# A change to a kernel

A Trainium2 kernel in Tile. Each change is traced through the code before it is run; then its result is given, and at the end why.

## The inputs

From the reference program:

~~~python
D_MODEL = 1024
BATCH = 1
SEQ = 1024
DEPTH = 2
GRID_W = 64
CTX_LEN = 256
CHUNK = 128
WINDOW = 128
HEAD_DIM = 64
N_GROUPS = 4
GROUP_WIDTH = D_MODEL // N_GROUPS
MIX_WIDTH = N_GROUPS * GROUP_WIDTH
N_HEADS = GROUP_WIDTH // HEAD_DIM
N_KV_HEADS = N_HEADS // 2
KV_WIDTH = N_KV_HEADS * HEAD_DIM
IN_SPLITS = (2 * GROUP_WIDTH, GROUP_WIDTH,
             GROUP_WIDTH, GROUP_WIDTH, GROUP_WIDTH, GROUP_WIDTH,
             GROUP_WIDTH, KV_WIDTH, KV_WIDTH, GROUP_WIDTH,
             GROUP_WIDTH, KV_WIDTH, KV_WIDTH, GROUP_WIDTH)
IN_WIDTH = 11 * GROUP_WIDTH + 4 * KV_WIDTH
ROPE_BASE = 10000.0
RMS_EPS = 1e-6
ATTN_SCALE = HEAD_DIM ** -0.5
NEG_INF = -1e30
kernel_name = 'hybrid_parallel_group_flow_block'
_drawn_inputs = setup_inputs
def setup_inputs(seed: int = 0) -> dict:
    key = jax.random.key(seed)
    ks = jax.random.split(key, 20)
    f32 = jnp.float32
    nrm = lambda k, shape, s: jax.random.normal(k, shape, f32) * s
    base_rate = jnp.asarray(np.log(-np.log(1.0 - 2.0 ** (-5.0 - np.arange(N_HEADS)))), f32)
    return {
        'x': nrm(ks[0], (BATCH, SEQ, D_MODEL), 1.0),
        'c': nrm(ks[1], (BATCH, D_MODEL), 1.0),
        'ctx': nrm(ks[2], (BATCH, CTX_LEN, D_MODEL), 1.0),
        'c_ctx': nrm(ks[3], (D_MODEL,), 1.0),
        'norm_gain': 1.0 + nrm(ks[4], (DEPTH, D_MODEL), 0.02),
        'w_mod': nrm(ks[5], (DEPTH, D_MODEL, 3 * D_MODEL), 0.5 * D_MODEL ** -0.5),
        'b_mod': nrm(ks[6], (DEPTH, 3 * D_MODEL), 0.01),
        'w_in': nrm(ks[7], (DEPTH, D_MODEL, IN_WIDTH), D_MODEL ** -0.5),
        'w_out': nrm(ks[8], (DEPTH, MIX_WIDTH, D_MODEL), MIX_WIDTH ** -0.5),
        'mlp_mix': nrm(ks[9], (DEPTH, N_HEADS, CHUNK, CHUNK), CHUNK ** -0.5),
        'mlp_bias': 1.0 + nrm(ks[10], (DEPTH, N_HEADS, CHUNK), 0.1),
        'ret_decay_fwd': base_rate + nrm(ks[11], (DEPTH, N_HEADS), 0.05),
        'ret_decay_bwd': base_rate + nrm(ks[12], (DEPTH, N_HEADS), 0.05),
        'ret_norm': 1.0 + nrm(ks[13], (DEPTH, N_HEADS, HEAD_DIM), 0.02),
        'attn_q_norm': 1.0 + nrm(ks[14], (DEPTH, HEAD_DIM), 0.02),
        'attn_k_norm': 1.0 + nrm(ks[15], (DEPTH, HEAD_DIM), 0.02),
        'swa_q_norm': 1.0 + nrm(ks[16], (DEPTH, HEAD_DIM), 0.02),
        'swa_k_norm': 1.0 + nrm(ks[17], (DEPTH, HEAD_DIM), 0.02),
        'swa_sink': nrm(ks[18], (DEPTH, N_HEADS), 0.5),
    }
def setup_inputs(seed=0):
    import zlib
    import numpy as np
    out = dict(_drawn_inputs(seed))
    spreads = {}
    factors = {'norm_gain': 8.0,
     'b_mod': 5.959,
     'mlp_bias': 5.8,
     'ret_norm': 52.703,
     'attn_q_norm': 8.0,
     'attn_k_norm': 8.0,
     'swa_q_norm': 8.0,
     'swa_k_norm': 8.0,
     'swa_sink': 8.0}
    for name, (base, spread) in spreads.items():
        noise = np.random.default_rng([zlib.crc32(name.encode()), seed]).standard_normal(out[name].shape)
        drawn = base * np.exp(spread * noise) if base else spread * noise
        out[name] = jnp.asarray(drawn.astype(out[name].dtype))
    for name, factor in factors.items():
        out[name] = (out[name] * factor).astype(out[name].dtype)
    return out
~~~

## The kernel

This version passes the check below. Parts that the changes do not touch are left out, as marked.

~~~python
import heapq
from collections import deque
from contextlib import ExitStack
import numpy as np
import concourse.bacc as bacc
import concourse.bass as bass
import concourse.tile as tile
from concourse import mybir
from concourse.bass_utils import run_bass_kernel_spmd
F32 = mybir.dt.float32
F32R = mybir.dt.float32r
BF16 = mybir.dt.bfloat16
F16 = mybir.dt.float16
# ... lines 14 to 18 left out
NT = 10
# ... lines 20 to 27 left out
        "M03", "M13", "P11", "F4", "B5", "N4", "P03", "S2", "W6", "P12", "W7", "P10", "L", "F5", "Z4", "M20", "M22", "P13", "M04", "M21", "B6",
        "B7", "M24", "M23", "S3", "F6", "M14", "P21", "F7", "M32", "K", "P22", "M30", "M31", "M34", "P20", "P23", "P04", "P30", "P31", "P14", "P32",
        "M33", "P24", "P33", "P34")
LOOK = 300.0
SAFE = 300.0
LAG = 2500.0
PM = 6
TERMS = ((0, 0), (0, 1), (1, 0))
CHUNKS = ((0, 4), (4, 4), (8, 2))
P_SCALE = 16384.0
P_LOG = float(np.log(P_SCALE))
QK_SCALE = 4096.0
GELU_C = 0.7978845608028654
LOWS = 7
# ... lines 42 to 48 stand in the diff
    for p in range(2):
        a, b = r(128 * p, 128 * p + 128), r(64 * p, 64 * p + 64)
        cols[f"C{p}"] = np.concatenate([1792 + a, 2048 + b, 2176 + b])
        cols[f"D{p}"] = np.concatenate([2560 + a, 2816 + b, 2944 + b])
        cols[f"ua{p}"] = np.concatenate([a, 512 + a])
        cols[f"Bb{p}"] = np.concatenate([768 + a, 1536 + a])
    return cols
def _constants():
    f = np.float32
    p = np.arange(128)
    parts = {}
    parts["ident"] = np.eye(128, dtype=f)
    sel = np.zeros((128, 2), f)
# ... lines 62 to 89 left out
class Clock:
    def __init__(self, nc):
        self.nc, self.at = nc, 0
        self.free = {"PE": 0.0, "Activation": 0.0, "DVE": 0.0, "Pool": 0.0, "SP": 0.0}
        self.dma = self.stall = 0.0
        self.tiles, self.first = {}, {}
# ... lines 96 to 119 left out
    def read(self):
        todo = self.nc.cur_bb.bb.instructions
        last = None
        for i in todo[self.at:]:
            outs = [k for k in map(self.key, i.outs) if k]
# ... lines 125 to 127 left out
            ins = [k for k in map(self.key, i.ins) if k]
# ... lines 129 to 155 left out
        self.at = len(todo)
# ... lines 157 to 160 left out
class Program:
    def __init__(self, nc, tc, A, es, dbg):
        self.tc, self.A = tc, A
        self.V, self.S, self.G, self.T, self.SP = dbg.get("engines", (nc.vector, nc.scalar, nc.gpsimd, nc.tensor, nc.sync))
        pool = lambda n, **k: es.enter_context(tc.tile_pool(name=n, bufs=1, **k))
        self.cp, self.wp, self.gp = pool("const"), pool("w"), pool("gen")
# ... lines 167 to 174 left out
        self.slots.update({tag: [] for tag in ATT})
        self.tags, self.ended = {}, []
        self.stored, self.made = set(), set()
        self.lc = [None] * DEPTH
        self.mods = [{} for _ in range(DEPTH)]
        self.ready = [-1] * NT
# ... lines 181 to 186 left out
    def e(self, what):
        return self.V if ENGINES[what] == "V" else self.G
    def nm(self, s):
        self.uid += 1
        return f"{s}_{self.uid}"
    def tile(self, pool, shape, dt, tag, n, bufs=1):
        bufs = BUFS.get(tag, ATT.get(tag, bufs))
        name = self.nm(n)
        t = pool.tile(list(shape), dt, tag=tag, name=name, bufs=bufs)
        if tag in self.slots:
            assert self.slots[tag], f"no room for {n} in {tag}"
            self.slots[tag].sort()
            self.clock.first[t.tensor.name] = self.slots[tag].pop(0)
            self.tags[t.tensor.name] = tag
        return t
    def done(self, *tiles):
        for t in tiles:
            self.ended.append(t.tensor.name)
    def ga(self, shape=(128, 512), dt=F32, n="ga"):
        return self.tile(self.gp, shape, dt, "ga", n)
    def gv(self, shape=(128, 512), dt=F32, n="gv"):
        return self.tile(self.gp, shape, dt, "gv", n)
    def gg(self, shape=(128, 512), dt=F32, n="gg"):
        return self.tile(self.gp, shape, dt, "gg", n)
    def gd(self, shape=(128, 512), dt=F32, n="gd"):
        return self.tile(self.gp, shape, dt, "gd", n)
    def sm(self, e, n="sm"):
        return self.tile(self.gp, (128, 8 if e == "g" else 16), F32, "sm" + e, n)
# ... lines 215 to 218 left out
    def read(self):
        end = self.clock.read()
        for n in self.ended:
            self.slots[self.tags.pop(n)].append(max(self.clock.tiles.get(n, (0, 0))))
# ... lines 223 to 227 left out
    def later(self, fn, need="", when=None, wait=0.0):
        self.seq += 1
        need = [(x.partition(":")[0], int(x.partition(":")[2] or 1)) for x in need.split()]
        step = [wait, self.seq, fn, need, when]
        if self.kids is None:
            self.read()
            step[0] += self.now
            heapq.heappush(self.due, step)
        else:
            self.kids.append(step)
# ... lines 238 to 338 left out
    def unit_a(self, W, pair, last=False, layer=None, tiles=(0, 1)):
# ... lines 340 to 352 left out
    def unit_b(self, W, b, ch, last=False):
# ... lines 354 to 364 left out
    def constants(self):
        A, V, S, SP, cp = self.A, self.V, self.S, self.SP, self.cp
        _, self.cw = _constants()
# ... lines 368 to 372 left out
        S.dma_start(out=cst[:, :self.first], in_=A["consts"][:, :self.first])
        C = lambda k: cst[:, cw[k][0]:cw[k][1]]
# ... lines 375 to 382 left out
        S.activation(cth, cc, AF.Tanh, scale=0.5)
# ... lines 384 to 396 left out
        self.SP.dma_start(out=self.cst[:, self.first:], in_=c[:, self.first:self.small])
# ... lines 398 to 407 left out
        self.SP.dma_start(out=cols, in_=self.A["cols"][l])
# ... lines 409 to 478 left out
    def norm_pair(self, l, pair, xr, ss, x):
        V, S, G = self.V, self.S, self.G
        m, c = self.mods[l], (0 if pair < 4 else 1)
        st = self.sm("v", "nss")
# ... lines 483 to 486 left out
        def scale(i):
            V.tensor_scalar(x[:, i, :], xr[:, i, :], r[:, i:i + 1], None, ALU.mult)
            if i == 0:
                self.later(lambda: scale(1))
            else:
                self.done(r)
                self.scaled += 1
                for q in range(4):
                    self.pe(lambda q=q: part(q))
# ... lines 496 to 505 left out
        def shift(q, pt):
            k0 = 2 * q
            hf = self.ga(n="hf")
            for k in range(2):
                S.activation(hf[:, 256 * k:256 * k + 256], pt[:, 256 * k:256 * k + 256], AF.Identity,
                             scale=m["A"][:, k0 + k, c:c + 1], bias=m["B"][:, k0 + k, c:c + 1])
            self.done(pt)
            self.later(lambda: split(q, hf))
        def split(q, hf):
# ... lines 515 to 519 left out
            quarters.append(q)
# ... lines 521 to 524 left out
        self.later(lambda: scale(0))
    def layer_consts(self, l):
        A, V, S, SP, cp = self.A, self.V, self.S, self.SP, self.cp
# ... lines 528 to 530 left out
        SP.dma_start(out=mr.rearrange("p (h j) -> p h j", h=4), in_=A["mix"][l].rearrange("h i j -> i h j"))
        lt = t((128, 410), "lconst")
        SP.dma_start(out=lt[:, 0:406], in_=A["lconst"][l])
        gains = {"C": lt[:, 0:192], "D": lt[:, 192:384]}
# ... lines 535 to 538 left out
    def layer_tables(self, l, gains, rn, lg, lq, sk, mr):
        V, S, cp, lc = self.V, self.S, self.cp, self.lc[l]
        t = lambda shape, n, tag=None: self.tile(cp, shape, F32, tag or n, n)
        for typ in "CD":
            gn, mx = gains[typ], t((128, 8), f"gmx{typ}")
# ... lines 544 to 550 left out
            lc["c"][typ] = (mx[:, 6:7], mx[:, 7:8])
# ... lines 552 to 560 left out
        S.activation(cd, lq, AF.Exp, scale=128.0)
# ... lines 562 to 565 left out
        self.made.add(("gain", l))
        def mix():
# ... lines 568 to 571 left out
            self.made.add(("mix", l))
        self.pe(mix)
    def decay_tables(self, l):
        V, S, lc = self.V, self.S, self.lc[l]
        tab = self.gd(n="tab")
        self.SP.dma_start(out=tab, in_=self.A["consts"][:, self.cw["da"][0]:self.cw["da"][0] + 512])
        da, db, rf, rb = (tab[:, 128 * i:128 * i + 128] for i in range(4))
        dec = lc["dec"] = self.tile(self.gp, (128, 4, 128), F32, "vf", "dec")
        qd = lc["qd"] = self.tile(self.ap, (128, 2, 2, 128), F32, "vh", "qd")
        lg, lq = lc["lg"], lc["lq"]
        def products(h):
            tb = self.gv(n="tb")
            V.tensor_scalar(tb[:, :128], db, lg[:, 4 + h:5 + h], None, ALU.mult)
            V.scalar_tensor_tensor(dec[:, h, :], da, lg[:, h:h + 1], tb[:, :128], ALU.mult, ALU.add)
# ... lines 586 to 590 left out
        def exps():
            S.activation(dec, dec, AF.Exp)
            for p in range(2):
                for fb in range(2):
                    S.activation(qd[:, p, fb, :], rf if fb == 0 else rb, AF.Exp, scale=lq[:, 2 * p + fb:2 * p + fb + 1])
            self.done(tab)
            self.made.add(("decay", l))
# ... lines 598 to 600 left out
    def order(self):
        return (0, 1) if self.last else (2, 0, 1)
    def branches(self, l):
        self.l, self.last = l, l == DEPTH - 1
        st = {}
        for gi, g in enumerate(GROUPS):
# ... lines 607 to 626 left out
            elif g == "Bv":
                self.later(lambda: self.decay_tables(l), "gd vf vh")
# ... lines 629 to 633 left out
        self.until(lambda: not self.jobs and all(len(self.slots[tag]) == n for tag, n in ATT.items()))
    def qkv_group(self, W, typ, p, start=False):
        V, S, G = self.V, self.S, self.G
        l = self.l
        inv = self.tile(self.gp, (128, 1), F32, f"inv{typ}{p}", "inv", 1)
        qk, vh, vf = None, None, None
        got, sent = set(), set()
        table = lambda: (("gain", l) in self.made)
        def begin(pair, ps, nh=3):
            self.later(lambda: first(pair, ps, nh), "ga:2", lambda: vf is not None or self.has("vf"))
# ... lines 644 to 651 left out
        def first(pair, ps, nh=3):
            nonlocal vf
            if vf is None:
                vf = self.tile(self.gp, (128, NT, 64), F32, "vf", "vf")
            w = 64 * nh
# ... lines 657 to 660 left out
            S.activation(vf[:, 2 * pair:2 * pair + 2, :], raw[:, :, w:w + 64], AF.Copy)
            got.add(pair)
            self.later(lambda: second(pair, ev, raw, sq, nh), "smv smg:2")
            if len(got) == 5:
                self.later(largest, "smv")
        def second(pair, ev, raw, sq, nh):
            ss = self.sm("v", "ss")
            V.reduce_sum(ss[:, 0:2 * nh].rearrange("p (t h) -> p t h", t=2), sq.rearrange("p t (h d) -> p t h d", d=64), axis=AX.X)
            r = self.rstd(ss[:, 0:2 * nh], 2 * nh, 1.0 / 64)
            self.done(sq, ss)
            self.later(lambda: third(pair, ev, raw, r, nh), "gv")
        def third(pair, ev, raw, r, nh):
            w = 64 * nh
            qn = self.gv((128, 2, w), n="qn")
            V.tensor_mul(qn.rearrange("p t (h d) -> p t h d", d=64), raw[:, :, 0:w].rearrange("p t (h d) -> p t h d", d=64),
                         r[:, 0:2 * nh].rearrange("p (t h) -> p t h", t=2).unsqueeze(3).to_broadcast([128, 2, nh, 64]))
            self.done(ev, r)
            self.later(lambda: gained(pair, qn, nh), "gg", lambda: ("gain", l) in self.made)
        def gained(pair, qn, nh):
            w = 64 * nh
            qg = self.gg((128, 2, w), n="qg")
            G.tensor_mul(qg, qn, self.lc[l]["gain"][typ][:, 192 - w:192].unsqueeze(1).to_broadcast([128, 2, w]))
# ... lines 683 to 685 left out
            else:
                self.later(lambda: sixth(pair, qg, nh), "st")
# ... lines 688 to 690 left out
        def fourth(pair, qg):
            sw = self.ga((128, 12, 2, 16), n="sw")
            qv = qg.rearrange("p t (a b f) -> p (t a) b f", b=2, f=16)
            for b in range(2):
                S.activation(sw[:, :, b, :], qv[:, :, 1 - b, :], AF.Copy)
            qr = self.gv((128, 2, 192), n="qr")
            turned_by(V, qr.rearrange("p t (h d) -> p t h d", d=64), qg.rearrange("p t (h d) -> p t h d", d=64), self.cos, pair)
            self.done(qg)
            self.later(lambda: fifth(pair, sw, qr), "gg")
        def fifth(pair, sw, qr):
            rt = self.gg((128, 2, 192), n="rt")
            turned_by(G, rt.rearrange("p t (h d) -> p t h d", d=64), sw.rearrange("p (t h a) b f -> p t h (a b f)", t=2, h=3), self.sin, pair)
            self.e("rope").tensor_add(qr, qr, rt)
# ... lines 704 to 733 stand in the diff
                self.later(queue)
        def largest():
            vm = self.sm("v", "vm")
            V.tensor_reduce(vm[:, 0:1], vf.rearrange("p t d -> p (t d)"), axis=AX.X, op=ALU.max, apply_absolute_value=True)
            self.pe(lambda: spread(vm))
        def spread(vm):
            pt = self.pm("vx")
            self.T.matmul(pt[:, 0:128], vm[:, 0:1].to_broadcast([128, 128]), self.ident, start=True, stop=True)
            self.done(vm)
            self.later(lambda: scales(pt), "smv")
        def scales(pt):
            vs = self.sm("v", "vs")
            V.reduce_max(vs[:, 2:3], pt[:, 0:128], axis=AX.X)
# ... lines 747 to 750 left out
            self.later(lambda: split(vs), "vh")
        def split(vs):
            t = self.tile(self.ap, (128, NT, 128), F16, "vh", "vh")
            S.activation(t[:, :, 0:64], vf, AF.Identity, scale=vs[:, 1:2], bias=self.zero)
            self.later(lambda: low(vs, t))
        def low(vs, t):
            nonlocal vh
            V.scalar_tensor_tensor(t[:, :, 64:128], vf, vs[:, 1:2], t[:, :, 0:64], ALU.mult, ALU.subtract)
            self.done(vf, vs)
            vh = t
        def queue():
            left = {"scores": 0, "values": 0}
            def over(what):
                left[what] -= 1
                if left[what] == 0:
                    self.done(qk if what == "scores" else vh)
            for ch in range(self.nchunks()):
                t0, n = CHUNKS[ch]
                box = {"left": 0, "over": over, "all": left}
                for t in range(t0, t0 + n):
                    self.attend(typ, p, qk, lambda: vh, inv, t, t0, n, box)
# ... lines 772 to 775 left out
        for pair in pairs:
# ... lines 777 to 781 left out
    def attend(self, typ, p, qk, vh, inv, t, t0, n, box):
        l = self.l
        if t >= NL:
            keys, masks = [8, 9], [None] * 2
        elif typ == "C":
            keys, masks = list(range(NT)), [None] * NT
        else:
            keys, masks = [8, 9, t], [None] * 3
            if t > 0:
                keys.insert(2, t - 1)
                masks.insert(2, 0)
            if t < NL - 1:
                keys.append(t + 1)
                masks.append(1)
        for heads in ([0], [1]) if len(keys) == NT else ([0, 1],):
            banks = -(-len(heads) * len(keys) // 4)
            box["left"] += 1
            for what in box["all"]:
                box["all"][what] += 1
            self.jobs.append(([("pm", banks)], lambda: self.flight < 3, lambda heads=heads: self.scores(typ, p, qk, vh, inv, t, t0, n, box, heads, keys, masks)))
    def scores(self, typ, p, qk, vh, inv, t, t0, n, box, heads, keys, masks):
        V, S, G, T, SP = self.V, self.S, self.G, self.T, self.SP
        l, lc, nk = self.l, self.lc[self.l], len(keys)
        nh, ws, w = len(heads), 128 * nk, 128 * nk * len(heads)
# ... lines 806 to 821 stand in the diff
            cn = lc["c"][typ][1]
            mx = self.sm("v", "mx")
            P = self.tile(self.ap, (128, 1280), F32, "P", "P")
            col = 4
            for s in range(nh):
                first, i = col, 0
                while i < nk:
                    o, m = s * nk + i, 1
                    mk = self.mask_of(masks, i, 1)
                    while i + m < nk and (o + m) % 4 and self.mask_of(masks, i, m + 1) is not None:
                        m += 1
                        mk = self.mask_of(masks, i, m)
                    c = 128 * (o % 4)
                    V.tensor_tensor_reduce(out=P[:, 128 * o:128 * (o + m)], in0=sp[o // 4][:, c:c + 128 * m], in1=mk,
                                           scale=1.0, scalar=-3e38, op0=ALU.add, op1=ALU.max, accum_out=mx[:, col:col + 1])
# ... lines 837 to 842 left out
                if typ == "C":
                    V.tensor_scalar(mx[:, s:s + 1], top, cn, P_LOG, ALU.mult, ALU.add)
                else:
                    V.tensor_scalar(mx[:, s:s + 1], top, cn, lc["nsink"][:, 2 * p + heads[s]:2 * p + heads[s] + 1], ALU.mult, ALU.min)
            if typ == "D":
                V.tensor_scalar(mx[:, 0:nh], mx[:, 0:nh], P_LOG, None, ALU.add)
            self.done(*sp)
            self.later(lambda: exp(P, mx), "", lambda: "sum" in box or self.has("sms"))
        def exp(P, mx):
            if "sum" not in box:
                box["sum"] = self.sm("s", "sum")
            for s, h in enumerate(heads):
                sv, col = box["sum"], 2 * (t - t0) + h
                S.activation(P[:, ws * s:ws * s + ws], P[:, ws * s:ws * s + ws], AF.Exp, scale=lc["c"][typ][0], bias=mx[:, s:s + 1], accum_out=sv[:, col:col + 1])
                if typ == "D":
                    S.activation(sv[:, 8 + col:9 + col], lc["sink"][:, 2 * p + h:2 * p + h + 1], AF.Exp, bias=mx[:, s:s + 1])
            self.done(mx)
            self.later(lambda: high(P), "HL")
        def high(P):
            HL = self.tile(self.ap, (128, 2560), F16, "HL", "HL")
            S.activation(HL[:, 0:w], P[:, 0:w], AF.Copy)
            self.later(lambda: low(P, HL), "PT")
        def low(P, HL):
            pt = self.tile(self.ap, (128, 20, 128), F16, "PT", "PT")
            c = w * LOWS // 8
            for E, a, b in ((V, 0, c), (G, c, w)):
                E.tensor_sub(HL[:, w + a:w + b], P[:, a:b], HL[:, a:b])
            self.done(P)
            self.flight -= 1
            SP.dma_start_transpose(out=pt[:, 0:w // 64, :], in_=HL[:, 0:2 * w])
            self.done(HL)
            self.pe(lambda: values(pt), "pm", lambda: vh() is not None)
        def values(pt):
            O = self.pm("O")
            for j, (s, kt) in enumerate(cols):
                for pl in range(2):
                    m = 128 - 64 * pl
                    T.matmul(O[:, 128 * s:128 * s + m], pt[:, pl * len(cols) + j, :], vh()[:, kt, 0:m],
# ... lines 881 to 884 left out
        def out(O):
            if "M" not in box:
                box["M"] = self.tile(self.gp, (128, 512), F32, "M", "M")
            M, c = box["M"], 128 * (t - t0) + 64 * heads[0]
            ov = O[:, :128 * nh].rearrange("p (h s d) -> p h s d", h=nh, s=2)
            mv = M[:, c:c + 64 * nh].rearrange("p (h d) -> p h d", h=nh)
            S.activation(mv, ov[:, :, 0, :], AF.Copy)
            self.later(lambda: add(M, mv, ov, O))
        def add(M, mv, ov, O):
            V.tensor_add(mv, mv, ov[:, :, 1, :])
            self.done(O)
            box["left"] -= 1
            if box["left"] == 0:
                gi = 0 if typ == "C" else 1
                self.later(lambda: norm(M, gi), "gd smv", lambda: ("silu", l, gi, p, t0) in self.made)
        def norm(M, gi):
            gt = self.gd(n="gt")
            SP.dma_start(out=gt[:, :128 * n], in_=self.sgd[l][gi, p, :, 128 * t0:128 * (t0 + n)])
            sv, rs = box["sum"], self.sm("v", "rs")
            if typ == "D":
# ... lines 905 to 917 left out
        def gate(pt, gt):
# ... lines 919 to 921 left out
            self.later(lambda: self.store_mixed(BLOCKS[f"{typ}{p}"], t0, n, m))
# ... lines 923 to 930 left out
    def store_mixed(self, blk, t0, n, src):
        dst = self.mxd[self.l][t0:t0 + n, :, blk, :].rearrange("t p j -> p t j")
        self.SP.dma_start(out=dst, in_=src[:, :128 * n].rearrange("p (t j) -> p t j", t=n))
        self.done(src)
        self.stored |= {(self.l, t, blk) for t in range(t0, t0 + n)}
    def silu2(self, ps, n, then):
        def begin():
            raw = self.evac(ps, n)
            th = self.ga(n="th")
            self.S.activation(th[:, :n], raw[:, :n], AF.Tanh, scale=0.5)
            self.later(lambda: fin(raw, th), "gv")
        def fin(raw, th):
            o = self.gv(n="sl")
            self.V.scalar_tensor_tensor(o[:, :n], th[:, :n], 1.0, raw[:, :n], ALU.add, ALU.mult)
# ... lines 945 to 947 left out
    def gelu2(self, ps, n, then):
# ... lines 949 to 953 left out
        def poly(raw, w):
            self.e("gelu1").tensor_scalar(w[:, :n], w[:, :n], 0.044715, 1.0, ALU.mult, ALU.add)
# ... lines 956 to 959 left out
        def tanh(raw, w):
            self.S.activation(w[:, :n], w[:, :n], AF.Tanh, scale=GELU_C)
            self.later(lambda: fin(raw, w), "gv")
        def fin(raw, w):
            o = self.gv(n="ge")
            self.V.scalar_tensor_tensor(o[:, :n], w[:, :n], 1.0, raw[:, :n], ALU.add, ALU.mult)
# ... lines 966 to 968 left out
    def gate_group(self, W, gi):
        for b in range(2):
            for ch in self.order():
                t0, n = CHUNKS[ch]
                def store(o, b=b, t0=t0, n=n):
                    def go():
                        self.SP.dma_start(out=self.sgd[self.l][gi, b, :, 128 * t0:128 * (t0 + n)], in_=o[:, :128 * n])
                        self.done(o)
                        self.made.add(("silu", self.l, gi, b, t0))
# ... lines 978 to 980 left out
    def v_group(self, W):
        V, S, T = self.V, self.S, self.T
        lc = self.lc[self.l]
        def mix(g, pair):
            mo = self.pm("mo")
            mv, gv = (a.rearrange("p (c h d) -> p c h d", c=2, d=64) for a in (mo, g))
            for h in range(4):
                T.matmul(mv[:, :, h, :], lc["mixT"][:, h, :], gv[:, :, h, :], start=True, stop=True)
            self.done(g)
            self.later(lambda: bias(mo, pair), "gv")
        def bias(mo, pair):
            sv = self.gv(n="sv")
            for c in range(2):
                V.scalar_tensor_tensor(sv[:, 256 * c:256 * c + 256].rearrange("p (h d) -> p h d", d=64),
                                       mo[:, 256 * c:256 * c + 256].rearrange("p (h d) -> p h d", d=64), 0.5,
                                       lc["mbias"].unsqueeze(2).to_broadcast([128, 4, 64]), ALU.mult, ALU.add)
            self.done(mo)
            self.pe(lambda: turn(sv, pair))
        def turn(sv, pair):
            pt = self.pm("svt")
            for b in range(2):
                for c in range(2):
                    T.transpose(pt[:, 256 * b + 128 * c:256 * b + 128 * c + 128], sv[:, 256 * c + 128 * b:256 * c + 128 * b + 128], self.ident)
# ... lines 1004 to 1008 left out
        def store(so, pair):
            for b in range(2):
                self.SP.dma_start(out=self.svd[self.l][b, :, 256 * pair:256 * pair + 256], in_=so[:, 256 * b:256 * b + 256])
            self.done(so)
            self.made.add(("v", self.l, pair))
        pairs = range(4) if self.last else (4, 0, 1, 2, 3)
        for pair in pairs:
            ps = self.unit_a(W, pair, last=pair == 3)
            self.gelu2(ps, 512, lambda g, pair=pair: self.pe(lambda: mix(g, pair), "pm", lambda: ("mix", self.l) in self.made))
    def ua_group(self, W, p):
        V, G, l = self.V, self.G, self.l
        for ch in self.order():
# ... lines 1021 to 1027 left out
            def both(box, t0, n, w):
# ... lines 1029 to 1031 left out
                sv = self.tile(self.gp, (128, 512), F32, "M", "svl")
                self.SP.dma_start(out=sv[:, :w], in_=self.svd[l][p, :, 128 * t0:128 * t0 + w])
# ... lines 1034 to 1052 left out
    def ret_v_group(self, W, st):
        def keep(pair, ps):
            if "v" not in st:
                st["v"] = self.tile(self.ap, (128, NT, 256), F32, "qkt", "vt")
            self.S.activation(st["v"][:, 2 * pair:2 * pair + 2, :].rearrange("p t c -> p (t c)"), ps, AF.Copy)
            self.done(ps)
            st["values"] = st.get("values", 0) + 1
        for pair in (4, 0, 1, 2, 3):
            ps = self.unit_a(W, pair, last=pair == 3)
            self.later(lambda pair=pair, ps=ps: keep(pair, ps), "qkt" if pair == 4 else "", None if pair == 4 else lambda: "v" in st)
    def ret_k_group(self, W, st):
        V, S, T, lc = self.V, self.S, self.T, self.lc[self.l]
        kvs, sts = {}, {}
        st["st"], st["S"] = sts, set()
        def get(p, ch, ps):
            t0, n = CHUNKS[ch]
            if "k" not in st:
                st["k"] = self.tile(self.ap, (128, 2, NT * 128), F32, "qkt", "kT")
            S.activation(st["k"][:, p, 128 * t0:128 * (t0 + n)], ps[:, :128 * n], AF.Copy, scale=0.125)
            self.done(ps)
            self.pe(lambda: turn(p, ch))
        def turn(p, ch):
# ... lines 1075 to 1085 stand in the diff
            self.done(pk)
            self.pe(lambda: products(p, ch, kf), "pm", lambda: st.get("values") == 5)
        def products(p, ch, kf):
            t0, n = CHUNKS[ch]
            vt = st["v"]
            po = self.pm("kvp")
            for i in range(n):
                for fb in range(2):
                    o = 128 * i + 64 * fb
                    for h in range(2):
                        c = 128 * p + 64 * h
                        T.matmul(po[64 * h:64 * h + 64, o:o + 64], kf[:, fb, i, h, :], vt[:, t0 + i, c:c + 64], start=True, stop=True)
            self.done(kf)
            self.later(lambda: keep(p, ch, po), "P PT" if ch == 2 else "", None if ch == 2 else lambda: p in kvs and (p, ch - 1) in kvs)
        fs, bs = [8, 9, 0, 1, 2, 3, 4, 5, 6, 7], [9, 8, 7, 6, 5, 4, 3, 2, 1, 0]
        def keep(p, ch, po):
            t0, n = CHUNKS[ch]
            if ch == 2:
                kvs[p] = self.tile(self.ap, (128, NT, 2, 64), F32, "P", "kv")
                sts[p] = self.tile(self.ap, (128, NT, 2, 64), F32, "PT", "st")
                kvs[p, -1] = True
            kvs[p, ch] = True
            S.activation(kvs[p][:, t0:t0 + n].rearrange("p t f d -> p (t f d)"), po[:, :128 * n], AF.Copy)
# ... lines 1109 to 1118 left out
        def end(p):
            scan(p, (), range(5, 9))
            self.done(kvs[p])
            self.later(lambda: st["S"].add(p))
        def scan(p, fwd, bwd):
            steps = [(0, fs[s], fs[s + 1]) for s in fwd], [(1, bs[s], bs[s + 1]) for s in bwd]
            both = [x for i in range(max(map(len, steps))) for y in steps for x in y[i:i + 1]]
            for fb, a, b in both:
                V.scalar_tensor_tensor(sts[p][:, b, fb, :], sts[p][:, a, fb, :], lc["cd"][:, 2 * p + fb:2 * p + fb + 1],
                                       kvs[p][:, a, fb, :], ALU.mult, ALU.add)
        for ch in (2, 0, 1):
            for p in range(2):
                ps = self.unit_b(W, p, ch, p == 1 and ch == 1)
                self.later(lambda p=p, ch=ch, ps=ps: get(p, ch, ps), "qkt" if (p, ch) == (0, 2) else "", None if (p, ch) == (0, 2) else lambda: "k" in st)
    def ret_out_group(self, W, p, st):
        V, S, G, T, lc = self.V, self.S, self.G, self.T, self.lc[self.l]
        order = ((1, 0) if p == 0 else (0, 1)) if self.last else (2, 0, 1)
        kT, vt, states = (lambda: st["k"][:, p, :]), (lambda: st["v"]), (lambda: st["st"][p])
        left = [len(order)]
        def ready(qT, ch, box):
            st["busy"] = True
            t0, n = CHUNKS[ch]
            pcs = [self.pm("sc") for _ in range(2)]
            for t in range(t0, t0 + n):
                for h in range(2):
                    i = 128 * (t - t0)
                    T.matmul(pcs[h][:, i:i + 128], kT()[64 * h:64 * h + 64, 128 * t:128 * t + 128],
                             qT[64 * h:64 * h + 64, i:i + 128], start=True, stop=True)
            qf = self.tile(self.ap, (128, 2, 512), F32, "HL", "qf")
            for fb, E in ((0, V), (1, G)):
                q = qf[:, fb, :]
# ... lines 1150 to 1159 stand in the diff
            self.done(*pcs)
            self.pe(lambda: outs(sc, qf, ch, box), "pm:2")
        def outs(sc, qf, ch, box):
            t0, n = CHUNKS[ch]
            st["busy"] = False
            ys = [self.pm("y") for _ in range(2)]
            for i in range(n):
                o = slice(64 * i, 64 * i + 64)
                for h in range(2):
                    T.matmul(ys[h][:, o], sc[:, h, 128 * i:128 * i + 128], vt()[:, t0 + i, 128 * p + 64 * h:128 * p + 64 * h + 64], start=True, stop=False)
                for fb in range(2):
                    for h in range(2):
                        r = slice(64 * h, 64 * h + 64)
                        T.matmul(ys[h][:, o], qf[r, fb, 128 * i:128 * i + 128], states()[r, t0 + i, fb, :], start=False, stop=fb == 1)
            self.done(sc, qf)
            left[0] -= 1
            if left[0] == 0:
# ... lines 1177 to 1187 left out
        def sums(ys, sq, ch, box):
# ... lines 1189 to 1193 left out
            self.later(lambda: scale(ys, r, ch, box), "vh")
        def scale(ys, r, ch, box):
            n = CHUNKS[ch][1]
            yr = self.tile(self.ap, (128, 512), F32, "vh", "yr")
            yv = yr[:, :128 * n].rearrange("p (t h d) -> p t h d", h=2, d=64)
            rv = r[:, :2 * n].rearrange("p (t h) -> p t h", h=2)
            for h in range(2):
                V.tensor_mul(yv[:, :, h, :], ys[h][:, :64 * n].rearrange("p (t d) -> p t d", d=64), rv[:, :, h].unsqueeze(2).to_broadcast([128, n, 64]))
            self.done(r, *ys)
            self.pe(lambda: turn(yr, ch, box))
# ... lines 1204 to 1208 left out
        def gate(yt, ch, box):
# ... lines 1210 to 1215 left out
            if st["gates"] == 2 * len(order):
                self.done(lc["qd"])
            self.later(lambda: self.store_mixed(BLOCKS[f"B{p}"], t0, n, m))
        def query(ps, ch, box):
            qT = self.evac(ps, 128 * CHUNKS[ch][1])
            self.pe(lambda: ready(qT, ch, box), "pm:2 HL", lambda: p in st["S"] and not st.get("busy") and ("decay", self.l) in self.made)
        for ch in order:
# ... lines 1223 to 1225 left out
            ps = self.unit_b(W, 1, ch, ch == order[-1])
# ... lines 1227 to 1229 left out
    def split_mixed(self, t0, n, k0, nk, src):
# ... lines 1231 to 1235 left out
        self.S.activation(hi, src, AF.Copy)
        self.e("mlow").tensor_sub(lo, src, hi.bitcast(F32))
    def load_mixed(self, t, k0, nk):
        mr = self.gd(n="mr")
        self.SP.dma_start(out=mr[:, :128 * nk], in_=self.mxd[self.l][t, :, k0:k0 + nk, :].rearrange("p k j -> p (k j)"))
# ... lines 1241 to 1248 left out
    def project(self, l, x_in):
        V, G, SP, A, last = self.V, self.G, self.SP, self.A, self.last
        npair = 4 if last else 5
        rp = self.swap(f"res{l}")
        if True:
            XR = [rp.tile([128, 2, 1024], F32, name=f"xr{l}_{i}") for i in range(npair)]
            gb = [rp.tile([128, 1024], F32, name=f"gb{l}_{c}") for c in range(1 if last else 2)]
            if not last:
                room = [XR[4]] + XR[:3] + [rp.tile([128, 2, 1024], F32, name="xn")]
            self.squares = [rp.tile([128, 8], F32, name=f"sq{l}_{i}") for i in range(0 if last else npair)]
            def load_gate(c, lo, hi):
                SP.dma_start(out=gb[c][:, lo:hi], in_=self.gated[l][c:c + 1, lo:hi].to_broadcast([128, hi - lo]))
            def load_x(pair, lo, hi):
                SP.dma_start(out=XR[pair][:, :, lo:hi], in_=x_in(pair)[:, :, lo:hi])
            first, rest = [lambda: load_gate(0, 0, 256)], [lambda: load_gate(0, 256, 1024)]
            if not last:
                first.append(lambda: load_gate(1, 0, 256))
                rest.append(lambda: load_gate(1, 256, 1024))
            for pair in range(4) if last else (4, 0, 1, 2, 3):
                first.append(lambda pair=pair: load_x(pair, 0, 256))
                rest.append(lambda pair=pair: load_x(pair, 256, 1024))
# ... lines 1270 to 1288 left out
    def residual(self, l, n, pair, tiles, ps, xr, gb, room):
# ... lines 1290 to 1298 left out
        if l == DEPTH - 1:
            self.later(lambda: self.SP.dma_start(
                out=self.A["out"][o:o + 128 * m, 256 * n:256 * n + 256].rearrange("(t p) c -> p t c", p=128), in_=xs))
        else:
# ... lines 1303 to 1311 left out
            if n == 3 and pair < 4:
                self.later(lambda: self.SP.dma_start(out=self.x1[2 * pair:2 * pair + 2].rearrange("t p c -> p t c"), in_=xr))
    def swap(self, name):
        self.es2.close()
        self.ap = self.es2.enter_context(self.tc.tile_pool(name=name, bufs=1, reuse_waits="tile"))
        if name.startswith("att"):
            self.slots.update({tag: [self.now] * n for tag, n in ATT.items()})
        elif name.startswith("res"):
            self.slots.update({tag: [] for tag in ATT})
        return self.ap
    def run(self):
        self.es2 = ExitStack()
        with self.es2:
            self.constants()
            for l in range(DEPTH):
                self.parts = [0] * NT
                self.branches(l)
                self.project(l, self.x_in0 if l == 0 else self.x_in1)
    def start(self, first):
        A, V, S, G, T, SP = self.A, self.V, self.S, self.G, self.T, self.SP
        sp = self.swap("start")
        xt, wm, order, boxes, rs, acc = {}, {}, [4, 0, 5, 1, 6, 2, 7, 3], {}, {}, {}
        self.gi = 0
        W0 = self.wt.setdefault(0, [])
        through = [0] * 4
        def load_wm(i):
            t = wm[i] = self.tile(sp, (128, 8, 256), F32, "wm", "wm", 2)
            SP.dma_start(out=t, in_=A["wmod"][0, order[i]])
        def stats(pair):
            x = xt[pair]
            ss = self.sm("sv"[pair % 2], "nss")
            for i in range(2):
                if pair % 2:
                    junk = self.gv((128, 1024), BF16, n="junk")
                    V.tensor_tensor_reduce(out=junk, in0=x[:, i, :], in1=x[:, i, :], scale=1.0, scalar=0.0,
# ... lines 1347 to 1354 left out
        def scale(pair):
            for i in range(2):
                V.tensor_scalar(xt[pair][:, i, :], xt[pair][:, i, :], rs[pair][:, i:i + 1], None, ALU.mult)
            self.done(rs[pair])
# ... lines 1359 to 1364 left out
        def modulate(q, pair):
# ... lines 1366 to 1372 left out
            for k in range(2):
                S.activation(hf[:, 256 * k:256 * k + 256], pt[:, 256 * k:256 * k + 256], AF.Identity,
                             scale=m["A"][:, k0 + k, c:c + 1], bias=m["B"][:, k0 + k, c:c + 1])
# ... lines 1376 to 1430 left out
    pair = np.stack([f.reshape(2, 2, 2), b.reshape(2, 2, 2)], axis=-1)
# ... lines 1432 to 1456 left out
~~~

## The check

Each version is built for the chip and then run in the instruction-level simulator with its race detector on. The run must end, and the outputs must be finite and agree with the reference within bounds. A version can fail by a data race, a semaphore race, a deadlock, NaN or inf, wrong values, a read of memory that it has not written, or a refusal by the build. The simulator fills memory that was never written with NaN and refuses most reads of bytes that still belong to an earlier tile. Tile gives a tile its slot at its first write; tiles of one tag take their slots in the order in which the code first writes them, while other ready work may be reordered; a deadlock over slots is found when the kernel is built. The race detector takes semaphore waits and drains, with what follows from them, as order. Queue order serves between TensorE's matmuls and transposes, except in the row-tile case below; on another engine it does not order a compute instruction's write after an earlier compute instruction's read, whatever the distance. It also counts as data races, when nothing orders them, two engines on one PSUM bank and 32-partition quadrant, reads included; two matmuls from different row tiles of one tiling mode into one bank and quadrant; and two Pool instructions in which different Q7 cores both read or both write the same 16 partitions, the cores being counted from each operand's start partition. A wait on an engine's compute instruction covers its earlier compute instructions. Most reads of SBUF or PSUM bytes last written under another tensor's name are refused, padding included.

## Change 1, to the kernel above

~~~diff
--- before.py
+++ after.py
@@ -42,7 +42,7 @@
 ENGINES = {"qslow0": "G", "qslow1": "G", "sclow0": "V", "sclow1": "V", "qlow": "V", "klow": "G", "wilow0": "G", "wilow1": "G", "wilow2": "G", "wilow3": "G", "wtlow0": "G", "wtlow1": "V", "wtlow2": "G", "wtlow3": "V", "wolow0": "G", "wolow1": "G", "wolow2": "G", "wolow3": "G", "gelu1": "G", "gelu2": "V",
            "hlow": "V", "msum": "G", "ynorm": "V", "res": "V", "rope": "G", "mlow": "V"}
 BUFS = {"ga": 4, "gv": 4, "gg": 2, "gd": 4, "st": 2, "M": 2, "vf": 1, "smv": 6, "smg": 4, "sms": 3, "raw": 4, "w": 5, "pj": 2, "pm": PM}
-ATT = {"qkt": 2, "P": 2, "HL": 2, "PT": 3, "vh": 2, "kf": 2}
+ATT = {"qkt": 2, "P": 2, "HL": 2, "PT": 3, "vh": 2}
 def _group_columns():
     r = np.arange
     cols = {"gg": r(2304, 2560), "sg": r(3072, 3328), "v": r(256, 512), "Bk": r(1024, 1280), "Bv": r(1280, 1536)}
@@ -704,30 +704,38 @@
             self.done(sw, rt)
             self.later(lambda: sixth(pair, qr), "st")
         def sixth(pair, qr, nh=3):
-            st = self.tile(self.gp, (128, 2, 4, 128), F16, "st", "st")
+            st = self.tile(self.gp, (128, 2, 5, 128), F16, "st", "st")
             q4 = qr[:, :, 0:128].rearrange("p t (h d) -> p t h d", h=2) if nh == 3 else None
             k4 = qr[:, :, 64 * nh - 64:64 * nh].unsqueeze(2).to_broadcast([128, 2, 2, 64])
             kv = lambda b: st[:, :, b, :].rearrange("p t (u d) -> p t u d", u=2)
+            qs = st[:, :, 0:2, :].rearrange("p t b (u d) -> p t (b u) d", u=2)
             if nh == 3:
-                S.activation(st[:, :, 0:2, 0:64], q4, AF.Copy)
+                S.activation(qs[:, :, 0:4:3, :], q4, AF.Copy)
+                if typ == "C":
+                    for h in range(2):
+                        S.activation(st[:, :, 4, 64 - 64 * h:128 - 64 * h], q4[:, :, h, :], AF.Copy)
             S.activation(kv(2), k4, AF.Copy)
-            self.later(lambda: seventh(pair, st, qr, q4, k4, kv))
-        def seventh(pair, st, qr, q4, k4, kv):
+            self.later(lambda: seventh(pair, st, qr, q4, k4, kv, qs))
+        def seventh(pair, st, qr, q4, k4, kv, qs):
             if q4 is not None:
-                self.e("qlow").tensor_sub(st[:, :, 0:2, 64:128], q4, st[:, :, 0:2, 0:64])
+                self.e("qlow").tensor_sub(qs[:, :, 1:3, :], q4, qs[:, :, 0:4:3, :])
             self.e("klow").tensor_sub(kv(3), k4, kv(2))
             self.done(qr)
             self.later(lambda: turned(pair, st, q4 is None), "", lambda: qk is not None or self.has("qkt"))
         def turned(pair, st, keys):
             nonlocal qk
             if qk is None:
-                qk = self.tile(self.ap, (128, NT, 4, 128), F16, "qkt", "qkt")
+                qk = self.tile(self.ap, (128, NT, 5, 128), F16, "qkt", "qkt")
             if keys:
                 for t in range(2):
                     self.SP.dma_start_transpose(out=qk[:, 2 * pair + t, 2:4, :], in_=st[:, t, 2:4, :].rearrange("p b j -> p (b j)"))
             else:
-                self.SP.dma_start_transpose(out=qk[:, 2 * pair:2 * pair + 2, :, :].rearrange("p t b j -> p (t b) j"),
-                                            in_=st.rearrange("p t b j -> p (t b j)"))
+                if typ == "C":
+                    self.SP.dma_start_transpose(out=qk[:, 2 * pair:2 * pair + 2, :, :].rearrange("p t b j -> p (t b) j"),
+                                                in_=st.rearrange("p t b j -> p (t b j)"))
+                else:
+                    for t in range(2):
+                        self.SP.dma_start_transpose(out=qk[:, 2 * pair + t, 0:4, :], in_=st[:, t, 0:4, :].rearrange("p b j -> p (b j)"))
             self.done(st)
             sent.add(pair)
             if len(sent) == 5:
@@ -806,16 +814,30 @@
         cols = [(s, kt) for s in range(nh) for kt in keys]
         sp = [self.pm("S") for _ in range(0, w, 512)]
         self.flight += 1
+        runs, opened = [[], []], set()
         for s in range(nh):
             i = 0
             while i < nk:
                 o, m = s * nk + i, 1
                 while i + m < nk and keys[i + m] == keys[i] + m and (o + m) % 4:
                     m += 1
-                for b in (2, 3):
-                    c = 128 * (o % 4)
-                    T.matmul(sp[o // 4][:, c:c + 128 * m], qk[:, t, heads[s], :], qk[:, keys[i]:keys[i] + m, b, :], start=(b == 2), stop=(b == 3))
+                c = 128 * (o % 4)
+                T.matmul(sp[o // 4][:, c:c + 128 * m], qk[:, t, heads[s], :], qk[:, keys[i]:keys[i] + m, 2, :],
+                         start=o // 4 not in opened, stop=False)
+                opened.add(o // 4)
+                runs[s if nh == 2 else o // 4 % 2].append((s, o, keys[i], m))
                 i += m
+        left = {o // 4: 0 for r in runs for _, o, _, _ in r}
+        for r in runs:
+            for _, o, _, _ in r:
+                left[o // 4] += 1
+        order = [(g, x) for i in range(max(map(len, runs))) for g in range(2) for x in runs[g][i:i + 1]]
+        for g, (s, o, k, m) in order:
+            r = slice(64 * g, 64 * g + 64)
+            c = 128 * (o % 4)
+            left[o // 4] -= 1
+            T.matmul(sp[o // 4][:, c:c + 128 * m], qk[r, t, heads[s] if g == heads[s] else 4, :], qk[r, k:k + m, 3, :],
+                     start=False, stop=left[o // 4] == 0)
         box["over"]("scores")
         self.later(lambda: largest(), "smv P")
         def largest():
@@ -1075,11 +1097,11 @@
             t0, n = CHUNKS[ch]
             pk = self.pm("ktp")
             self.turn(pk, st["k"][:, p, 128 * t0:128 * (t0 + n)], n, "k")
-            self.later(lambda: scale(p, ch, pk), "kf")
+            self.later(lambda: scale(p, ch, pk), "HL")
         def scale(p, ch, pk):
             n = CHUNKS[ch][1]
             pkv = pk[:, :128 * n].rearrange("p (t h d) -> p t h d", h=2, d=64)
-            kf = self.tile(self.ap, (128, 2, 4, 2, 64), F32, "kf", "kf")
+            kf = self.tile(self.ap, (128, 2, 4, 2, 64), F32, "HL", "kf")
             V.tensor_mul(kf[:, 0, :n], pkv, lc["kd"][:, 0, 2 * p:2 * p + 2].unsqueeze(1).unsqueeze(3).to_broadcast([128, n, 2, 64]))
             for h in range(2):
                 S.activation(kf[:, 1, :n, h, :], pkv[:, :, h, :], AF.Identity, scale=lc["kd"][:, 1, 2 * p + h:2 * p + h + 1], bias=self.zero)
@@ -1150,10 +1172,10 @@
                 E.tensor_mul(q[:, :128 * n].rearrange("p (t j) -> p t j", t=n), qT[:, :128 * n].rearrange("p (t j) -> p t j", t=n),
                              lc["qd"][:, p, fb, :].unsqueeze(1).to_broadcast([128, n, 128]))
             self.done(qT)
-            self.later(lambda: decay(pcs, qf, ch, box), "kf")
+            self.later(lambda: decay(pcs, qf, ch, box), "HL")
         def decay(pcs, qf, ch, box):
             n = CHUNKS[ch][1]
-            sc = self.tile(self.ap, (128, 2, 512), F32, "kf", "sc")
+            sc = self.tile(self.ap, (128, 2, 512), F32, "HL", "sc")
             for h in range(2):
                 V.tensor_mul(sc[:, h, :128 * n].rearrange("p (t j) -> p t j", t=n), pcs[h][:, :128 * n].rearrange("p (t j) -> p t j", t=n),
                              lc["dec"][:, 2 * p + h, :].unsqueeze(1).to_broadcast([128, n, 128]))
~~~

### Trace

1. Hunks in order.
- `ATT`: tag "kf" (2 slots) is removed.
- `sixth`/`seventh`: `st` grows to (128,2,5,128) F16. `qs` views blocks 0:2 as four halves of 64. The high parts go to `qs[0:4:3]`, the low parts to `qs[1:3]`. For "C", block 4 takes copies of the high parts.
- `turned`: `qk` grows to (128,NT,5,128). "C" sends one transpose of 5 blocks per tile; "D" sends blocks 0:4 per tile.
- `scores`: the `b=2` matmuls get `start` once per bank. The `b=3` matmuls become 64-row matmuls on `qk[r, ...]`, with `r` 0:64 or 64:128, into the banks `sp[o // 4]`.
- Retention: `kf` and `sc` move from tag "kf" to tag "HL".

2. Layout of `st`. Halves 0 and 3 are block 0 columns 0:64 and block 1 columns 64:128. Halves 1 and 2 are block 0 columns 64:128 and block 1 columns 0:64. After the transpose, block 0 has hi0 in rows 0:64 and lo0 in rows 64:128. Block 1 has lo1 in rows 0:64 and hi1 in rows 64:128. `kv(2)` holds the key's high part twice, so the full 128-row product with block 2 still gives (hi+lo)·khi. `seventh` subtracts half 0 to make half 1 and half 3 to make half 2, matching the heads. Block 4: h=0 writes columns 64:128 (hi0), h=1 writes 0:64 (hi1). In `scores`, g=1 with head 0 reads block 4 rows 64:128 (hi0), and g=0 with head 1 reads block 4 rows 0:64 (hi1). Both are right. The term lo·klo is dropped, a product of two fp16 residues, about 2^-22 relative. The values hold.

3. Unwritten bytes. Does a transpose read a block nobody wrote? For "C" with nh=3, all five blocks of `st` are written before the full transpose. For "D", `st[:, t, 0:4, :]` skips block 4. For `keys`, only 2:4 is read. Is `qk` block 4 read for "D"? `attend` gives heads `[0, 1]` there, so `runs[s]` makes g = s = heads[s], and the index is `heads[s]`. The same holds for "C" context tiles with keys [8, 9]. Block 4 is read only when nh=1, which needs `len(keys) == NT`, type "C", a latent tile sent by the full transpose. No unwritten read arises.

4. Space and tags. `qk` grows from 10240 to 12800 bytes per partition, two slots, +5120. The "kf" tag held 2 × 4096 = 8192 bytes and is gone. "HL" is 5120 bytes per slot and holds `kf` and `sc` of 4096. `st` grows from 2048 to 2560, two slots, +1024. The net is −2048 bytes. Can two "HL" slots deadlock? `ready` takes `qf` and sets `st["busy"]`; `decay` takes the second slot for `sc`; `outs` frees both with `self.done(sc, qf)`. `query` refuses a second `ready` while busy, so two `qf` never hold both slots before a `decay`. `kf` is freed in `products`, which waits on `st.get("values") == 5`, work that takes "qkt" and not "HL". The scheduler's own lines are left out. The printed lines close no cycle.

5. Written-bits, nh=1. Keys are 0..9, three banks. Runs: o=0 (m=4, bank 0), o=4 (m=4, bank 1), o=8 (m=2, bank 2). Each opens its bank with start=True. The groups are `o // 4 % 2` = 0, 1, 0. The second pass goes g0 to bank 0, g1 to bank 1, g0 to bank 2. Each adds where its bits are set, and neighbouring row tiles land in different banks. This case is clean.

6. Written-bits, nh=2. With keys [8, 9], nk=2, w=512, there is one bank. s=0: o=0, m=2, columns 0:256, start=True. s=1: o=2, m=2, columns 256:512, start=False since bank 0 is in `opened`. The Trainium skill's page "PSUM — Partial Sum Buffer" states that a first matmul clears the bits of the whole bank and that later groups on disjoint columns then overwrite. So s=1 overwrites, and the second pass accumulates on both. The sums are right.

7. Row tiles, nh=2. `runs[0] = [(0,0,8,2)]`, `runs[1] = [(1,2,8,2)]`, so `order` is g=0 then g=1. The first matmul reads `qk[0:64, t, 0, :]` and `qk[0:64, 8:10, 3, :]` and writes `sp[0][:, 0:256]`. The next reads partitions 64:128 and writes `sp[0][:, 256:512]`. The Trainium skill's page "TensorE: Matmul & The Clock Gate" states that the row tile comes from the operands' start partition, and that small-K matmuls in distinct row groups run concurrently. These are row tiles 0 and 64 of one 64-row mode, both writing all 128 partitions of one bank. Does anything order them? Both write the same tile on the same engine, in disjoint columns, back to back, and no wait is written. Queue order does not serve across row tiles, and the PSUM page says different row tiles may not access one bank at the same time. The passing code avoids this in `ready` with `pcs[h]`, one bank per row tile; the new loop lacks that split. This is a bank conflict.

8. The window cases of "D". t=0: keys [8,9,0,1], nk=4. Head 0 fills bank 0 and head 1 fills bank 1, with no sharing. t=7: keys [8,9,6,7], likewise clean. t=3: keys [8,9,2,3,4], nk=5, three banks. s=0 gives o=0 (m=2), o=2 (m=2), o=4 (m=1, bank 1). s=1 gives o=5 (m=2, bank 1), o=7 (m=1, bank 1), o=8 (m=2, bank 2). The order is g0 bank 0, g1 bank 1, g0 bank 0, g1 bank 1, g0 bank 1, g1 bank 2. The fourth and fifth matmuls are adjacent, from different row tiles, into bank 1. The conflict recurs for t=1 to 6 in both layers, whichever way `nchunks` treats the context tiles.

9. Legality. The 64-row operands both start at partition 0 or 64, are F16 in SBUF, and give at most 512 columns. The strided copy `qs[:, :, 0:4:3, :]` steps only inside the partition. The new ScalarE copies into block 4 touch bytes apart from their neighbours. No refusal follows from the printed lines.

10. Weighing. Layout, written-bits, space and unwritten reads close in steps 2 to 6 and 9. A slot deadlock on "HL" is only a remote possibility. The conflict of steps 7 and 8 stands on every schedule, at the first two-head job that shares a bank. The forecast is a data race on a PSUM bank in the second matmul loop of `scores`.

Verdict before the run: it fails with a data race (chance of passing: 7 in 100).

### Result

The version failed with a data race.

~~~text
PsumBankConflict: PSUM bank conflict (core 0): PE WRITE(S_526_2796) and the earlier PE WRITE(S_526_2796) both use PSUM bank 4, partitions 0-31, and nothing orders them: the earlier instruction is PE instruction #1768 and engine PE is only synchronized with PE instructions through #1675. PSUM collision: two Tensor Engine matmuls from different row tiles (stationary operands at SBUF partitions 0 and 64, tiling mode 64x128) write the same PSUM bank quadrant (partitions 0-127 and 0-127) without ordering. The PE array runs different row tiles of one tiling mode concurrently; on trn2 this is NRT error 1004 (PSUM_COLLISION) at 4 or more fp32 columns per matmul and silently wrong sums at 1-2 columns.
Prior Instruction I-2799 :  PE Matmult out=[dt.float32@S_526_2796_set:[[512, 128], [1, 256]]] in=[dt.float16@qkt_214_1102_set+5504:[[6400, 64], [640, 2], [1, 128]], dt.float16@qkt_214_1102_set+5120:[[6400, 64], [1, 128]]] start_tensor_calc=False stop_tensor_calc=False tile_size=(64, 128) tile_position=(0, 0) ldweights=False 
Current Instruction I-2800 :  PE Matmult out=[dt.float32@S_526_2796_set+256:[[512, 128], [1, 256]]] in=[dt.float16@qkt_214_1102_set+415104:[[6400, 64], [640, 2], [1, 128]], dt.float16@qkt_214_1102_set+414848:[[6400, 64], [1, 128]]] start_tensor_calc=False stop_tensor_calc=True tile_size=(64, 128) tile_position=(64, 0) ldweights=False 
~~~

## Trying a fix

Step 7 found this fault. I-2799 at `tile_position=(0, 0)` writes S_526_2796 columns 0:256 and I-2800 at `(64, 0)` writes from +256, both in bank 4; PE is synchronized only through #1675. Step 8 gives the same slip for bank 1 at nk=5. Banks holding both heads need one row tile.

~~~diff
--- before.py
+++ after.py
@@ -829,4 +829,5 @@
                 i += m
         left = {o // 4: 0 for r in runs for _, o, _, _ in r}
+        shared = {x[1] // 4 for x in runs[0]} & {x[1] // 4 for x in runs[1]}
         for r in runs:
             for _, o, _, _ in r:
@@ -834,5 +835,5 @@
         order = [(g, x) for i in range(max(map(len, runs))) for g in range(2) for x in runs[g][i:i + 1]]
         for g, (s, o, k, m) in order:
-            r = slice(64 * g, 64 * g + 64)
+            r = slice(0, 128) if o // 4 in shared else slice(64 * g, 64 * g + 64)
             c = 128 * (o % 4)
             left[o // 4] -= 1
~~~

Banks with both heads now take only full 128-row matmuls. Block heads[s] holds hi and lo in either order and block 3 holds klo twice, so they add (hi+lo)·klo. Unshared banks keep one 64-row tile each; `outs` already mixes full and half rows within a bank. Slots, bytes, flags and matmul counts stay the same. The remaining risk is a later fault hidden by this one, such as wrong bytes in the reused "HL" slots or in block 4. Chance of passing: 88 in 100.

The patched version passed the check.

The run confirms that full 128-row matmuls with at most one 64-row tile per bank pass both the PSUM check and the value check; the patched version was not run on a chip. The patch cures the fault. It gives up the row-tile overlap for the keys `[8, 9]` jobs and for the jobs with nk=5. At nk=5 banks 0 and 2 keep their 64-row matmuls, but full-row matmuls into bank 1 stand between those of the two row tiles. The jobs with nk=4 and the "C" latent tiles keep the alternation of row tiles over different banks. The printed code shows no further place to mend.

## Why change 1 failed

Different row tiles of one tiling mode must not write one bank and quadrant unordered, even in disjoint columns; the message and the Trainium skill's page "PSUM — Partial Sum Buffer" agree on this. The kernel before the change used 128-row score matmuls, for which queue order serves.

The fault is one that a chip would meet (not run): at 256 columns per matmul that page gives error 1004.

The trace in hindsight. Steps 7 and 8 decided it. Step 1 can be read as one transpose per tile for "C"; the code sends one transpose of ten blocks for the pair of tiles, which does not bear on the fault.

Step 4 rested on left-out scheduler lines; the patched version keeps the move to "HL" and passed, so no deadlock or space refusal arose there. It also keeps the layout and `opened` logic of steps 2 and 6, and its values agreed with the reference. In shared banks it adds the lo·klo term that step 2 counts as dropped. The failing run stopped before it reported a window conflict of step 8; the patched version lacks that conflict, since bank 1 at nk=5 takes full-row matmuls only.

To carry over. When matmuls are cut to 64 rows so that two row tiles run together, list the PSUM bank of each matmul for every shape of the loop, and check that no 32-partition quadrant of a bank receives both row tiles without a wait or an explicit drain between them; disjoint columns do not help.
